# A change to a kernel

A Trainium2 kernel in raw Bass. Each change is traced through the code before it is run; then its result is given, and at the end why.

## The inputs

From the reference program:

~~~python
D_MODEL = 2048
BATCH = 1
SEQ = 512
DEPTH = 1
DEC_BATCH = 8
DEC_SEQ = 8
PAST_LEN = 2048
PAGE_SIZE = 128
N_HEADS = 8
QK_NOPE_DIM = 128
QK_ROPE_DIM = 64
V_HEAD_DIM = 128
Q_RANK = 512
KV_RANK = 256
MLA_WIDTH = N_HEADS * V_HEAD_DIM
MLA_SCALE = (QK_NOPE_DIM + QK_ROPE_DIM) ** -0.5
ROPE_THETA = 10000.0
Q_BLOCK = 128
POOL_GROUPS = 4
POOL_WINDOWS = (2, 4, 8, 16)
POOL_GROUP_DIM = 128
POOL_WIDTH = POOL_GROUPS * POOL_GROUP_DIM
POOL_STATE_LEN = 15
MEM_TOKENS = 256
MEM_HEADS = 4
MEM_HEAD_DIM = 128
MEM_WIDTH = MEM_HEADS * MEM_HEAD_DIM
D_MIX = MLA_WIDTH + POOL_WIDTH + MEM_WIDTH
D_IN = Q_RANK + KV_RANK + QK_ROPE_DIM + POOL_WIDTH + MEM_WIDTH + D_MIX
SPLIT_POINTS = (Q_RANK, Q_RANK + KV_RANK, Q_RANK + KV_RANK + QK_ROPE_DIM,
                Q_RANK + KV_RANK + QK_ROPE_DIM + POOL_WIDTH,
                Q_RANK + KV_RANK + QK_ROPE_DIM + POOL_WIDTH + MEM_WIDTH)
RMS_EPS = 1e-6
kernel_name = "hymba_mla_pool_memory_decode_step"
~~~

The reference program's inputs, by name, type and shape:

~~~text
x_prompt: float32 [1, 512, 2048]
x_sample: float32 [8, 8, 2048]
mem_prompt: float32 [1, 256, 2048]
cache_ckv: float32 [1, 160, 128, 256]
cache_krope: float32 [1, 160, 128, 64]
page_table: int32 [8, 16]
state_pool: float32 [1, 8, 15, 512]
cache_mem_k: float32 [1, 8, 256, 4, 128]
cache_mem_v: float32 [1, 8, 256, 4, 128]
attn_norm: float32 [1, 2048]
mem_norm: float32 [1, 2048]
w_in: float32 [1, 2048, 3904]
q_a_norm: float32 [1, 512]
w_q_b: float32 [1, 512, 8, 192]
kv_a_norm: float32 [1, 256]
w_k_b: float32 [1, 256, 8, 128]
w_v_b: float32 [1, 256, 8, 128]
w_pool: float32 [1, 4, 128, 128]
pool_scale: float32 [1, 512]
w_mem_kv: float32 [1, 2048, 1024]
w_out: float32 [1, 2048, 2048]
final_norm: float32 [2048]
~~~

## The kernel

This version passes the check below. Parts that the changes do not touch are left out, as marked.

~~~python
import math
from contextlib import ExitStack
import numpy as np
import concourse.bass as bass
from concourse import mybir
F32 = mybir.dt.float32
F32R = mybir.dt.float32r
I32 = mybir.dt.int32
ALU = mybir.AluOpType
ACT = mybir.ActivationFunctionType
AX = mybir.AxisListType.X
P = 128
D = 2048
SEQ = 512
DB, DS = 8, 8
NS = DB * DS
T = SEQ + NS
# ... lines 18 to 20 left out
PAST, PAGE = 2048, 128
NPAGE = PAST // PAGE
NH, NOPE, ROPE, DV = 8, 128, 64, 128
QR, KVR = 512, 256
KV = KVR + ROPE
SCALE = (NOPE + ROPE) ** -0.5
# ... lines 27 to 45 left out
def f32(ap):
    return ap.bitcast(F32)
# ... lines 48 to 59 left out
def place(nc, below, name, shape, dtype=F32):
    with nc.sbuf_tensor(f"{name}_below", [P, max(below, 4) // 4], F32):
        if below:
            with nc.sbuf_tensor(name, shape, dtype) as one:
                return one
    with nc.sbuf_tensor(name, shape, dtype) as one:
        return one
class Map:
    def __init__(self, nc, start):
        self.nc, self.at = nc, start
    def __call__(self, name, shape, dtype=F32):
        one = place(self.nc, self.at, name, shape, dtype)
        self.at += 4 * math.prod(shape[1:])
        return one
# ... lines 74 to 76 left out
    def sem(self, name):
        one = self.held.enter_context(self.nc.semaphore(name))
        self.used.append(one)
        return one
# ... lines 81 to 113 left out
    before = u - (HI if u < FIRST + SPL else SPL)
# ... lines 115 to 135 left out
FIRST_X, WARM = 2 * P, 12
ROUND_ROWS = ((1, 2), (3, 4), (), (5,), (6,), (), (), ())
def front_stage(nc, a, s):
    with ExitStack() as ctx:
        sem = s.sem
        xraw, xhi, xlo, gx = s.xraw, s.xhi, s.xlo, s.gx
        at = Map(nc, 0)
# ... lines 143 to 152 left out
        at = Map(nc, mem)
# ... lines 154 to 163 left out
        def by_seq(ap):
            return ap[:, UPAD + SEQ:ULEN].rearrange("p (b t) -> p b t", t=UEXT)
# ... lines 166 to 168 left out
        x_hi, m_hi, m_lo, gx_in, gx0_in, kv_raw = sem("p_xhi"), sem("p_mhi"), sem("p_mlo"), sem("p_gmem"), sem("p_gx"), sem("p_kvraw")
        m_chain, m_root, evac, evac_v, ident = sem("p_mchain"), sem("p_mroot"), sem("p_evac"), sem("p_evac_v"), sem("p_ident")
        tab, xn = sem("p_tables"), [sem("p_xn0"), sem("p_xn1")]
        x_lo, sq, chain, root = sem("p_xlo"), sem("p_sq"), sem("p_chain"), sem("p_root")
# ... lines 173 to 175 left out
        tail, tail_sb, st_in = sem("p_tail"), sem("p_tail_sb"), sem("p_state_in")
        x0_hi, x0_lo = sem("p_x0hi"), sem("p_x0lo")
# ... lines 178 to 192 left out
        with nc.Block() as block:
# ... lines 194 to 301 left out
            def _(act):
# ... lines 303 to 328 left out
                for c, (k0, k1) in enumerate(X_CHUNKS):
                    act.wait_ge(xt_landed[c], 16)
                    for k in range(k0, k1):
                        if k == 1:
# ... lines 333 to 341 stand in the diff
                            load_row(k - 12)
                        if k % KV_K == KV_K - 1 or k == KD - 1:
                            act.wait_ge(x_hi, k + 1)
                            part = unit_rows(k // KV_K)
                            act.activation(xs[:, part, 0:NS], f32(xhi[:, part, SEQ:T]), ACT.Copy).then_inc(xs_hi, 1)
# ... lines 347 to 396 left out
            def _(dve):
                n = [0]
                def link(ins):
                    n[0] += 1
                    ins.then_inc(chain, 1)
                    dve.wait_ge(chain, n[0])
# ... lines 403 to 408 left out
                dve.tensor_tensor(s.wlo[:, 0, 0:KV], s.wraw[:, 0, 0:KV], f32(hi_slot(s, 0)[:, 0:KV]), ALU.subtract).then_inc(w0_lo, 1)
                for k in range(KD):
                    if k == 1:
# ... lines 412 to 418 stand in the diff
                                                 in1=f32(xhi[:, k, cols]), op0=ALU.mult, op1=ALU.subtract).then_inc(lo_done, 1)
                    if k % KV_K == KV_K - 1 or k == KD - 1:
                        dve.wait_ge(x_lo, k + 1)
                        part = unit_rows(k // KV_K)
                        dve.tensor_copy(xs[:, part, NS:2 * NS], f32(xlo[:, part, SEQ:T])).then_inc(xs_lo, 1)
                def memory(k):
                    dve.wait_ge(m_hi, k + 1)
                    dve.scalar_tensor_tensor(out=mlo[:, k, :], in0=mraw[:, k, :], scalar=gmem[:, k:k + 1],
                                             in1=f32(mhi[:, k, :]), op0=ALU.mult, op1=ALU.subtract).then_inc(m_lo, 1)
                    split_lo(dve, s, mem_unit(k), mem_unit(k) + 1)
                def u_evac(g):
# ... lines 430 to 436 left out
                    dve.tensor_tensor(by_seq(U[:, g, :])[:, :, STATE:UEXT],
                                      acc[:, 1, SEQ - TH:TH].rearrange("p (b t) -> p b t", t=DS),
                                      rbc[:, 1, SEQ - TH:TH].rearrange("p (b t) -> p b t", t=DS), ALU.mult).then_inc(u_ready, 1)
                    dve.tensor_tensor(us[:, g, :], acc[:, 1, SEQ - TH:TH], rbc[:, 1, SEQ - TH:TH], ALU.mult).then_inc(u_ready, 1)
                for i in range(MIXED):
                    memory(2 * i)
                    if i == 2:
                        dve.wait_ge(root, 2)
                        rsqrt(dve, link, rx[:, 1, :], rx[:, 2, :], rx[:, 7, :], rx[:, 3, :])
# ... lines 446 to 456 stand in the diff
                        dve.wait_ge(kv_low, 1)
                        dve.tensor_tensor(s.kvn[0:NS, 4, :], kv_bank(4)[0:NS], th[0:NS, 0:KV], ALU.add).then_inc(kv_raw, 1)
                        for r in range(4):
                            dve.tensor_copy(s.kvn[:, r, :], kv_bank(r)).then_inc(kv_raw, 1)
# ... lines 461 to 533 left out
            def _(pe):
                def latents(u):
                    w = [[v[:, KV * kk:KV * kk + KV] for v in split_pair(s, u)] for kk in range(KV_K)]
                    for kk, k in enumerate(kv_rows(u)):
                        if k == 0:
                            pe.wait_ge(w0_hi, 1)
# ... lines 540 to 552 stand in the diff
                    for kk, k in enumerate(kv_rows(u)):
                        pe.matmul(kv_bank(4), xs[:, k, :], w[kk][0], start=k == 0, stop=False)
                        last = pe.matmul(kv_bank(4), xs[:, k, :], w[kk][1], start=False, stop=k == KD - 1)
                    last.then_inc(s.w_used, 1)
                def memory(k):
                    u = mem_unit(k)
                    pe.wait_ge(m_lo, k + 1)
                    wait_split(pe, s, u)
                    w = split_pair(s, u)
                    for i in range(2):
                        x = (mhi[:, k, P * i:P * i + P], mlo[:, k, P * i:P * i + P])
                        if k == 0 and i == 1:
                            pe.wait_ge(kv_raw, 1)
                        for j in range(2):
                            last = product(pe, m_acc(i, j), x, [v[:, MW * j:MW * j + MW] for v in w], k == 0, k == KD - 1)
                    last.then_inc(s.w_used, 1)
# ... lines 569 to 641 left out
PW = 2 * KVR + PAGE
KW = PW - KVR
KRING, VRING, HRING = 3, 3, 2
VLAG = 5
STEPS = 4 * DB + 6
KEYS = PAST + NS
HEAD_W = 6 * P
DENSE = 4 * (2 * TH + GT * T + T + RAW * SLOT + SPL * SLOT + KD * T + KD)
# ... lines 650 to 665 stand in the diff
        mx, st = at("s_max", [P, 8]), at("s_stat", [P, 8])
        kr_raw = at.at
        kraw = at("k_raw", [P, KRING, 4, KW])
        kr = at("kr_hl", [P, 2, 512], F32R)
        kth = at("kt_hi", [P, HRING, 2, 512], F32R)
        v_raw = at.at
# ... lines 672 to 689 stand in the diff
        assert at.at <= v_raw
        s.early = DENSE + kr_raw, DENSE + at.at
        at = Map(nc, kr_raw)
        s.wqr_lo = at("wqr_lo", [P, 4, NH * ROPE], F32R)
        at.at = kr_raw + 8 * NH * ROPE * 4
        s.wvb_lo, s.wqk_lo = at("wvb_lo", [P, 2, NH * DV], F32R), at("wqk_lo", [P, 2, HEAD_W], F32R)
        ps = lambda n, sh: ctx.enter_context(nc.psum_tensor(n, sh, F32))
# ... lines 697 to 702 stand in the diff
        qn_ps, qn_sb, lat_ps, lat_hi, lat_lo = sem("q_qnp"), sem("q_qns"), sem("q_latp"), sem("q_lathi"), sem("q_latlo")
        rope_ps, roped, qrt_ps, qrt_hi, qrt_lo = sem("q_ropep"), sem("q_roped"), sem("q_qrtp"), sem("q_qrthi"), sem("q_qrtlo")
        kt_ps, kt_sb, vs_done = sem("q_ktp"), sem("q_kts"), sem("q_vs")
        s.middle_sums = z[:, (2 * FEATS - 1) % 3, 0:TH]
        half, z_out, bent, gated = sem("f_half"), sem("f_zout"), sem("f_bent"), sem("f_gated")
# ... lines 708 to 714 stand in the diff
        pv, o_low, o_sb, ot_ps, ot_sb = sem("s_pv"), sem("s_olow"), sem("s_osb"), sem("s_otps"), sem("s_otsb")
        def by_seq(ap, par):
            return ap.rearrange("p (h b t) -> p b h t", h=NH, b=DB)[:, par::2, :, :]
# ... lines 718 to 723 stand in the diff
        def keys_t(t, n):
            return t[:, n % KRING, :, 0:KVR].rearrange("p j (c k) -> p j c k", c=2)
        def key_rope(t, n):
            return t[:, n % KRING, :, KVR:KW]
        def gate_slot(j):
            return (j - GATE[0] + GR) % GT
        with nc.Block() as block:
            @block.sync
            def _(sp):
# ... lines 733 to 775 left out
                refill(8, QPARTS)
                for n in range(STEPS):
                    if n + KRING < QUADS:
                        load_keys(n + KRING)
# ... lines 780 to 786 stand in the diff
                        sp.wait_ge(sc_ps, QUADS)
                        sp.dma_start(s.wqr[:], a["w_qr"]).then_inc(wqr_in, 16)
                        sp.dma_start(s.wvb[:], a["w_vb"]).then_inc(s.wvb_in, 16)
                        for h in range(2):
                            sp.dma_start(s.wqk[:, h, :], a["w_qk"][h]).then_inc(s.wqk_in[h], 16)
# ... lines 792 to 797 stand in the diff
                    for p in range(p0, p1):
                        if p % 2:
                            u = FIRST + p // 2 + SPL
                            split_hi(act, s, min(u, UNITS), min(u + 1, UNITS))
                def fill(p0, p1):
                    for p in range(p0, p1):
                        fill_units(p, p + 1)
                        fill_gates(p, p + 1)
# ... lines 806 to 825 left out
                def exps(b, part):
                    at = mine(b, 0)
                    e = sc[at, 1024 * part:(1024, KEYS)[part]]
                    act.activation(e, e, ACT.Exp, bias=st[at, 1:2], scale=SCALE, accum_out=st[at, 2 + part:3 + part]).then_inc(exped, 1)
                act.activation(sq[:, 0:3, new], s.zq[:, 0:3, new], ACT.Square).then_inc(squared, 1)
                act.activation(sq[:, 0:3, old], s.zq[:, 0:3, old], ACT.Square).then_inc(squared, 1)
# ... lines 832 to 851 stand in the diff
                fill(9, QPARTS)
                for n in range(STEPS):
# ... lines 854 to 856 left out
                    if n < QUADS:
                        act.wait_ge(sc_ps, n + 1)
# ... lines 859 to 867 stand in the diff
                    fill(p0, min(p0 + 1, p1))
                    if n == STEPS - 3:
                        act.wait_ge(wqr_in, 16)
                        act.activation(s.wqr_hi[:], s.wqr[:], ACT.Copy).then_inc(wqr_done, 1)
                    if q == 0 and 2 <= b <= DB + 1:
# ... lines 873 to 875 left out
                        act.activation(ol[:], p_o[NS:2 * NS, 0:KVR], ACT.Copy).then_inc(o_low, 1)
                    if q == 0 and 1 <= b <= DB:
                        act.wait_ge(pa_ps, b)
                        act.activation(pt[:, 0:8, 0:NS], p_p[:].rearrange("p (g r) -> p g r", g=8), ACT.Copy).then_inc(pt_hi, 1)
                    if q == 1 and 1 <= b <= DB:
                        act.wait_ge(pb_ps, b)
# ... lines 882 to 888 stand in the diff
                    m = n - VLAG + 1
# ... lines 890 to 897 left out
            def _(dve):
                n = [0]
                def link(ins):
                    n[0] += 1
                    ins.then_inc(chain, 1)
                    dve.wait_ge(chain, n[0])
                t = [0]
                def tlink(ins):
                    t[0] += 1
                    ins.then_inc(tchain, 1)
                    dve.wait_ge(tchain, t[0])
                def fill_sums(p0, p1):
                    for p in range(p0, p1):
                        j, hf = FRONT + p // 4, p % 2
                        if p % 4 == 1 and p >= 4 and j - 1 in GATE:
                            q = j - 1 - GATE[0]
                            g = gt[:, gate_slot(j - 1), :]
                            dve.wait_ge(bent, q + 1)
                            dve.scalar_tensor_tensor(out=g, in0=th[:], scalar=1.0, in1=g, op0=ALU.add, op1=ALU.mult).then_inc(gated, 1)
                        if p % 4 >= 2 and p < PARTS - 1:
                            if hf:
                                dve.wait_ge(s.w_used, FIRST + p // 2 + 1)
                            else:
                                dve.wait_ge(half, p // 4 + 1)
                            acc = z[:, (2 * j + hf) % 3, 0:TH]
                            if j in GATE:
                                q = j - GATE[0] + GR
                                if hf == 0:
                                    dve.wait_ge(s.spilled[q % GT], 16 * (q // GT))
                                dve.scalar_tensor_tensor(out=gt[:, q % GT, TH * hf:TH * hf + TH], in0=acc, scalar=0.5, in1=rbc[:, hf, :],
                                                         op0=ALU.mult, op1=ALU.mult).then_inc(z_out, 1)
                            else:
                                dve.tensor_tensor(s.qm[:, j - QM[0], TH * hf:TH * hf + TH], acc, rbc[:, hf, :], ALU.mult).then_inc(z_out, 1)
                def fill_units(p0, p1):
                    for p in range(p0, p1):
                        if p % 2:
                            u = FIRST + p // 2 + SPL
                            split_lo(dve, s, min(u, UNITS), min(u + 1, UNITS))
                def fill(p0, p1):
                    for p in range(p0, p1):
                        fill_sums(p, p + 1)
                        fill_units(p, p + 1)
                def keys_lo(n):
# ... lines 941 to 944 left out
                    dve.tensor_tensor(keys_t(klo, n), keys_t(kraw, n),
                                      f32(kth[:, n % 2, :, :]).rearrange("p c (j k) -> p j c k", j=4), ALU.subtract).then_inc(kt_lo, 1)
                def values_lo(m):
                    dve.wait_ge(v_hi, m + 1)
                    dve.tensor_tensor(vlo[:, m % VRING, :, :], vraw[:, m % VRING, :, :], f32(vh[:, m % HRING, :, :]),
                                      ALU.subtract).then_inc(v_lo, 1)
                dve.wait_ge(s.w_used, FIRST)
# ... lines 952 to 958 stand in the diff
                    dve.wait_ge(pre, 1)
                    dve.tensor_tensor(sq[:, 0, cols], sq[:, 0, cols], sq[:, 1, cols], ALU.add).then_inc(pre, 1)
                dve.wait_ge(summed, 1)
                link(dve.tensor_scalar(v[:, new], p_m[:, 0:NS], 1.0 / QR, EPS, ALU.mult, ALU.add))
                dve.wait_ge(rooted, 1)
                link(dve.reciprocal(r[:, new], root[:, new]))
                newton(dve, link, v[:, new], root[:, new], r[:, new])
                dve.wait_ge(tab, 48)
                for k in range(4):
                    dve.scalar_tensor_tensor(out=s.zq[:, k, new], in0=s.zq[:, k, new], scalar=gq[:, k:k + 1], in1=r[:, new],
# ... lines 969 to 979 stand in the diff
                for k in range(4):
# ... lines 981 to 998 stand in the diff
                dve.wait_ge(msk_in, 32)
                for n_ in range(STEPS):
# ... lines 1001 to 1003 left out
                    if n_ < QUADS:
# ... lines 1005 to 1008 left out
                        dve.tensor_tensor_reduce(out=sc[at, 512 * q:512 * q + 512], in0=p_s[at, n_ % 2, :],
                                                 in1=low[at, :], scale=1.0, scalar=-3.0e38, op0=ALU.add, op1=ALU.max,
                                                 accum_out=mx[at, q:q + 1]).then_inc(sc_sb, 1)
                    if q == 3 and b < DB:
                        dve.wait_ge(sc_sb, n_ + 1)
# ... lines 1014 to 1022 stand in the diff
                    p0, p1 = parts_by(n_), parts_by(n_ + 1)
                    if n_:
                        fill_units(min(parts_by(n_ - 1) + 1, p0), p0)
                    fill(p0, min(p0 + 1, p1))
                    if q == 0 and 2 <= b <= DB + 1:
                        dve.wait_ge(o_low, b - 1)
                        dve.wait_ge(inv, b - 1)
                        tlink(dve.tensor_tensor(ol[:], p_o[0:NS, 0:KVR], ol[:], ALU.add))
# ... lines 1031 to 1037 stand in the diff
                        dve.tensor_tensor(pt[:, 0:8, NS:2 * NS], p_p[:].rearrange("p (g r) -> p g r", g=8),
# ... lines 1039 to 1044 stand in the diff
                    if q == 1 and 1 <= b <= DB:
                        dve.wait_ge(pt_hi, 3 * b - 1)
                        dve.tensor_tensor(pt[:, 8:16, NS:2 * NS], p_p[:].rearrange("p (g r) -> p g r", g=8),
                                          f32(pt[:, 8:16, 0:NS]), ALU.subtract).then_inc(pt_lo, 1)
                        e = mine(b - 1, 0)
                        dve.wait_ge(exped, 2 * b)
# ... lines 1051 to 1064 left out
            def _(pe):
                def fill(p0, p1):
                    for p in range(p0, p1):
                        u, hf = FIRST + p // 2, p % 2
                        j, second = FRONT + p // 4, p % 4 >= 2
                        if hf == 0:
                            wait_split(pe, s, u)
                        g = 2 * (p // 4) + hf
                        if not second and g >= 3:
                            pe.wait_ge(z_out, g - 2)
                        w = split_pair(s, u)
                        for kk in range(8):
                            k = kk + 8 * second
                            last = product(pe, z[:, (2 * j + hf) % 3, 0:TH], [x[:, P * kk:P * kk + P] for x in w],
                                           (xhi[:, k, TH * hf:TH * hf + TH], xlo[:, k, TH * hf:TH * hf + TH]), k == 0, k == KD - 1)
                        if hf:
                            last.then_inc(s.w_used, 1)
                        elif second:
                            last.then_inc(half, 1)
# ... lines 1084 to 1093 left out
                pe.wait_ge(normed, 4)
                pe.wait_ge(w_in[0], 16)
                for h in range(NH):
                    for k in range(4):
                        last = pe.matmul(p_o[:, NS * h:NS * h + NS], wqn[:, k, NOPE * h:NOPE * h + NOPE],
# ... lines 1099 to 1108 stand in the diff
                pe.wait_ge(qn_sb, 1)
                pe.wait_ge(kt_sb, 2)
# ... lines 1111 to 1123 left out
                for n in range(STEPS):
                    b, q = divmod(n, 4)
                    p0, p1 = parts_by(n), parts_by(n + 1)
                    if n < QUADS:
# ... lines 1128 to 1132 left out
                        out = p_s[:, n % 2, :]
                        for c in range(2):
                            pe.matmul(out, ql[:, b, c, :], kth[:, n % 2, c, :], start=c == 0, stop=False)
# ... lines 1136 to 1154 stand in the diff
                    if q == 1 and 1 <= b <= DB:
                        pe.wait_ge(pt_lo, 3 * b - 2)
                        for g in range(8):
# ... lines 1158 to 1163 stand in the diff
                            pe.wait_ge(pt_lo, 3 * (m // 4) + 1)
                            if m:
                                pe.wait_ge(o_sb, m // 4)
                        if m % 4 >= 2:
                            pe.wait_ge(pt_lo, 3 * (m // 4) + m % 4)
                        pe.wait_ge(v_lo, m + 1)
                        for j in range(4):
                            g = 4 * (m % 4) + j
# ... lines 1172 to 1185 stand in the diff
                            pe.wait_ge(pt_lo, 3 * (b - 1))
                        for g in range(8):
                            last = pe.transpose(p_p[:, NS * g:NS * g + NS], sc[mine(b - 1, 0), P * g:P * g + P], s.ident[mine(b - 1, 0), mine(b - 1, 0)])
                        last.then_inc(pa_ps, 1)
                    fill(min(p0 + 1, p1), p1)
def rope_heads(dve, link, q, cos, sin, tmp, out, heads, roped):
    q1, q2 = q[:, :, 0:32], q[:, :, 32:64]
    c, sn = over_heads(cos, heads), over_heads(sin, heads)
    link(dve.tensor_tensor(tmp[0], q1, c, ALU.mult))
    link(dve.tensor_tensor(tmp[1], q2, sn, ALU.mult))
    link(dve.tensor_tensor(tmp[2], q1, sn, ALU.mult))
    link(dve.tensor_tensor(tmp[3], q2, c, ALU.mult))
    for o in (0, ROPE):
        dve.tensor_tensor(out[:, :, o:o + 32], tmp[0], tmp[1], ALU.subtract).then_inc(roped, 1)
        dve.tensor_tensor(out[:, :, o + 32:o + 64], tmp[2], tmp[3], ALU.add).then_inc(roped, 1)
# ... lines 1201 to 1225 left out
        at = lambda off, name, shape, dtype=F32R: place(nc, off, name, shape, dtype)
# ... lines 1227 to 1242 left out
def attention_stage(nc, a, s):
    with ExitStack() as ctx:
        sem = s.sem
        W = HEAD_W
        wr, wl = s.wqk, s.wqk_lo
        at = Map(nc, 0)
# ... lines 1249 to 1258 left out
        msk = at("causal", [P, SEQ])
# ... lines 1260 to 1262 left out
        at = Map(nc, s.early[1])
# ... lines 1264 to 1269 left out
        at = Map(nc, operands)
        qmh, qml = at("qm_hi", [P, MH, SEQ], F32R), s.qm_lo
        kmh, kml = at("km_hi", [P, MH, MT], F32R), at("km_lo", [P, MH, MT], F32R)
        at = Map(nc, s.early[0])
# ... lines 1274 to 1276 left out
        at = Map(nc, 0)
        qp, pp = at("q_pad", [P, 16 * QROW]), at("p_pad", [P, 2, 4 * MROW])
        gp, od = s.gp, s.od
        ps = lambda n, sh: ctx.enter_context(nc.psum_tensor(n, sh, F32))
        p_t, p_s, p_qk, p_o = ps("pa_t", [P, 2, 512]), ps("pa_s", [P, 3, 512]), ps("pa_qk", [P, 2, 512]), ps("pa_o", [P, 512])
        qm_out = sem("o_qmout")
        tab, msk_in, w_in = sem("o_tab"), sem("o_msk"), s.wqk_in
# ... lines 1284 to 1290 left out
        sc_ps, nmax, exped, inv, scaled = sem("a_scps"), sem("a_nmax"), sem("a_exp"), sem("a_inv"), sem("a_scaled")
# ... lines 1292 to 1376 left out
        with nc.Block() as block:
# ... lines 1378 to 1688 left out
            def _(dve):
# ... lines 1690 to 1744 left out
                def rope_low(i):
# ... lines 1746 to 1755 left out
                def maxima(h, i):
# ... lines 1757 to 1760 left out
                    dve.tensor_tensor_reduce(out=p_rows(h, i), in0=sc_rows(i, n), in1=msk[:, SEQ - n:SEQ],
                                             scale=-SCALE, scalar=3.0e38, op0=ALU.add, op1=ALU.min,
# ... lines 1763 to 1777 left out
                def link(ins):
                    n_chain[0] += 1
                    ins.then_inc(g_chain, 1)
                    dve.wait_ge(g_chain, n_chain[0])
# ... lines 1782 to 1794 left out
                def m_divide(n):
                    dve.wait_ge(m_exp, 4 * n + 4)
                    dve.reciprocal(mst[:, n % 2, 3, :], mst[:, n % 2, 2, :]).then_inc(m_inv, 1)
                    dve.wait_ge(m_inv, n + 1)
                    for i in range(4):
                        dve.tensor_scalar(m_probs(n)[:, i, :], m_probs(n)[:, i, :], mst[:, n % 2, 3, i:i + 1], None, ALU.mult).then_inc(m_div, 1)
# ... lines 1801 to 1890 left out
                turned(LASTH, 0)
# ... lines 1892 to 1899 stand in the diff
                m_turned(0)
                m_divide(1)
# ... lines 1902 to 1979 left out
            def _(pe):
# ... lines 1981 to 2031 left out
                def scores(h, i):
# ... lines 2033 to 2130 left out
                def g_value(g, b):
                    if b == 0:
                        pe.wait_ge(gt_hi, 2 * g + 2)
                        if g:
                            pe.wait_ge(gd_sb, g)
                    pe.wait_ge(u_in[4 + b], 16 * g + 16)
                    for m in range(2):
                        last = pe.matmul(p_d, pp[:, m, P * b:P * b + P], unit(8 * g + 4 + b)[:, MW * m:MW * m + MW],
                                         start=b == 0 and m == 0, stop=b == 3 and m == 1)
                    last.then_inc(u_used, 1)
# ... lines 2141 to 2233 left out
                turn(LASTH, 0)
                turn(LASTH, 1)
# ... lines 2236 to 2243 stand in the diff
                g_value(0, 2)
                m_value(0)
# ... lines 2246 to 2287 left out
        sem = s.sem
# ... lines 2289 to 2295 left out
        s.ident, s.ones = sb("ident", [P, P]), sb("ones", [P, P])
        s.xraw, s.xlo = place(nc, 0, "x_raw", [P, KD, T]), place(nc, 0, "x_lo", [P, KD, T], F32R)
# ... lines 2298 to 2400 left out
~~~

## The check

Each version is built for the chip and then run in the instruction-level simulator with its race detector on. The run must end, and the outputs must be finite and agree with the reference within bounds. A version can fail by a data race, a semaphore race, a deadlock, NaN or inf, wrong values, a read of memory that it has not written, or a refusal by the build. The simulator fills memory that was never written with NaN and refuses most reads of bytes that still belong to an earlier tile.

## Change 1, to the kernel above

~~~diff
--- before.py
+++ after.py
@@ -333,9 +333,9 @@
                             split_hi(act, s, 0, 1, KV)
                         elif k and k % KV_K == 0:
                             split_hi(act, s, k // KV_K, k // KV_K + 1)
-                        if k == 0:
-                            act.activation(xhi[:, 0, 0:FIRST_X], xraw[:, 0, 0:FIRST_X], ACT.Identity, scale=gx[:, 0:1]).then_inc(x0_hi, 1)
-                            act.activation(xhi[:, 0, FIRST_X:T], xraw[:, 0, FIRST_X:T], ACT.Identity, scale=gx[:, 0:1]).then_inc(x_hi, 1)
+                        if k < 2:
+                            act.activation(xhi[:, k, 0:FIRST_X], xraw[:, k, 0:FIRST_X], ACT.Identity, scale=gx[:, k:k + 1]).then_inc(x0_hi, 1)
+                            act.activation(xhi[:, k, FIRST_X:T], xraw[:, k, FIRST_X:T], ACT.Identity, scale=gx[:, k:k + 1]).then_inc(x_hi, 1)
                         else:
                             act.activation(xhi[:, k, :], xraw[:, k, :], ACT.Identity, scale=gx[:, k:k + 1]).then_inc(x_hi, 1)
                         if k in (12, 13):
@@ -412,7 +412,7 @@
                         split_lo(dve, s, 0, 1, KV)
                     elif k and k % KV_K == 0:
                         split_lo(dve, s, k // KV_K, k // KV_K + 1)
-                    parts = ((slice(0, FIRST_X), x0_hi, x0_lo), (slice(FIRST_X, T), x_hi, x_lo)) if k == 0 else ((slice(0, T), x_hi, x_lo),)
+                    parts = ((slice(0, FIRST_X), x0_hi, x0_lo), (slice(FIRST_X, T), x_hi, x_lo)) if k < 2 else ((slice(0, T), x_hi, x_lo),)
                     for cols, hi_done, lo_done in parts:
                         dve.wait_ge(hi_done, k + 1)
                         dve.scalar_tensor_tensor(out=xlo[:, k, cols], in0=xraw[:, k, cols], scalar=gx[:, k:k + 1],
@@ -446,11 +446,12 @@
                         dve.wait_ge(ident, 3)
                         for r in range(TT):
                             dve.tensor_scalar(wide[:, P * r:P * r + P], s.ident[:], rx[:, 3, r:r + 1], None, ALU.mult).then_inc(diag, 1)
+                    memory(2 * i + 1)
+                    if i == 2:
                         dve.wait_ge(kv_raw, TT)
                         for r in range(TT):
                             m = rows(r)
                             dve.tensor_scalar(s.kvn[0:m, r, :], s.kvn[0:m, r, :], rx[0:m, 3, r:r + 1], None, ALU.mult).then_inc(kv_z, 1)
-                    memory(2 * i + 1)
                     if i == 0:
                         dve.wait_ge(prep, 2)
                         dve.wait_ge(s.w_used, KV_UNITS)
@@ -540,13 +541,13 @@
                             pe.wait_ge(w0_lo, 1)
                         else:
                             wait_split(pe, s, u)
-                        if k:
+                        if k < 2:
+                            pe.wait_ge(x0_lo, k + 1)
+                        else:
                             pe.wait_ge(x_lo, k + 1)
-                        else:
-                            pe.wait_ge(x0_lo, 1)
                         for i in range(4):
-                            if k == 0 and P * i == FIRST_X:
-                                pe.wait_ge(x_lo, 1)
+                            if k < 2 and P * i == FIRST_X:
+                                pe.wait_ge(x_lo, k + 1)
                             product(pe, kv_bank(i), (xhi[:, k, P * i:P * i + P], xlo[:, k, P * i:P * i + P]), w[kk], k == 0, k == KD - 1)
                     pe.wait_ge(xs_hi, u + 1)
                     pe.wait_ge(xs_lo, u + 1)
@@ -650,16 +651,18 @@
 FIRST = BASE + 2 * FRONT
 QPARTS = 12
 PARTS = 4 * (FEATS - FRONT)
+LONG = (6, 14, 22, 30)
+assert QPARTS + STEPS + len(range(0, STEPS, 4)) + len(LONG) == PARTS
 def parts_by(n):
-    return QPARTS + (PARTS - QPARTS) * n // STEPS
+    return QPARTS + sum(1 + (m % 4 == 0 or m in LONG) for m in range(n))
 def middle_stage(nc, a, s):
     with ExitStack() as ctx:
         sem = s.sem
         xhi, xlo, rbc, gt, th = s.xhi, s.xlo, s.rbc, s.gt, s.th
         at = Map(nc, 0)
         ql, qrs = at("q_lat", [P, DB, 2, 2 * NS], F32R), at("q_rope", [P, DB, 2 * NS], F32R)
-        ckt_s, krt_s = at("ckt_s", [P, 2 * NS]), at("krt_s", [ROPE, NS])
-        vs_hi, vs_lo = at("vs_hi", [NS, KVR], F32R), at("vs_lo", [NS, KVR], F32R)
+        ckt_s, krt_s = at("ckt_s", [P, 2 * NS]), at("krt_s", [P, NS])
+        vs_hi, vs_lo = at("vs_hi", [P, KVR], F32R), at("vs_lo", [P, KVR], F32R)
         pages = at("pages", [1, DB * NPAGE], I32)
         msk = at("new_mask", [P, 2 * NS - DS])
         gq, cs, sn = at("g_q", [P, 4]), at("cos_s", [NS, 32]), at("sin_s", [NS, 32])
@@ -672,18 +675,23 @@
         vraw = at("v_raw", [P, VRING, 4, KVR])
         vh = at("v_hi", [P, HRING, 4, KVR], F32R)
         low = at("s_low", [P, 512])
-        sc = at("scores", [P, KEYS])
+        sc = at("scores", [P, KEYS + NS])
         pt = at("probs_t", [P, NPAGE + 1, 2 * NS], F32R)
         ol, inv_s = at("o_lat", [NS, KVR]), at("s_inv", [NS, 8])
-        ttmp = at("tail_tmp", [P, NS])
+        tails = s.zq[:, :, SEQ:T]
         klo = place(nc, kr_raw, "k_lo", [P, KRING, 4, KW], F32R)
         vlo = place(nc, v_raw, "v_lo", [P, VRING, 4, KVR], F32R)
         at = Map(nc, kr_raw + 2 * 4 * 4 * KW)
         sq, v, root, r = at("zq_sq", [P, 4, T]), at("qv", [P, T]), at("qroot", [P, T]), at("qr", [P, T])
         rt = place(nc, kr_raw + 2 * 4 * 4 * KW, "rope_tmp", [NS, 4, NH * 32])
+        zs, wqrh = at("zq_s", [P, 4, 2 * NS], F32R), place(nc, kr_raw + 2 * 4 * 4 * KW, "wqr_h", [P, 4, NH * ROPE], F32R)
+        rsum = place(nc, kr_raw + 2 * 4 * 4 * KW + 4 * 4 * NH * 32, "rope_sum", [NS, NH * ROPE])
         at = Map(nc, v_raw)
         wqn, wqr, wkt = at("wqn", [P, 4, NH * NOPE]), at("wqr", [P, 4, NH * ROPE]), at("wkt", [P, NH, KVR])
+        wqrl = place(nc, v_raw + 4 * 4 * NH * NOPE, "wqr_l", [P, 4, NH * ROPE], F32R)
         qn, qrt = at("qn_s", [P, NH * NS]), at("qr_tok", [NS, NH, 2 * ROPE])
+        at = Map(nc, v_raw)
+        qraw, rraw = at("q_raw", [P, 2, DB // 2, 2 * NS]), at("qr_raw", [P, DB // 2, 2 * NS])
         at = Map(nc, kr_raw)
         s.wqr, s.wqr_hi, s.wvb, s.wqk = (at("wqr_p", [P, 4, NH * ROPE]), at("wqr_hi", [P, 4, NH * ROPE], F32R),
                                          at("wvb_p", [P, 2, NH * DV]), at("wqk_raw", [P, 2, HEAD_W]))
@@ -697,6 +705,8 @@
         z, p_s, p_p, p_o, p_m = ps("z3", [P, 3, 512]), ps("ps_s", [P, 2, 512]), ps("ps_p", [P, 512]), ps("ps_o", [P, 512]), ps("ps_m", [P, 512])
         w_in, tab, pg_in, msk_in = [sem(f"q_w{i}") for i in range(3)], sem("q_tab"), sem("q_pages"), sem("s_mask")
         new, old = slice(SEQ, T), slice(0, SEQ)
+        zeros = sem("s_zeros")
+        rope_hi, rope_lo, rope_low = sem("q_ropehi"), sem("q_ropelo"), sem("q_ropelow")
         squared, summed, chain, rooted, normed = sem("q_sq"), sem("q_sum"), sem("q_chain"), sem("q_root"), sem("q_norm")
         zq_out = sem("q_zqout")
         varied, pre_new, pre_old = sem("q_var"), sem("q_prenew"), sem("q_preold")
@@ -708,7 +718,7 @@
         k_in, v_in = [sem(f"s_kin{i}") for i in range(KRING)], [sem(f"s_vin{i}") for i in range(VRING)]
         kt_hi, kt_lo, kr_lo, v_hi, v_lo = sem("s_kthi"), sem("s_ktlo"), sem("s_krlo"), sem("s_vhi"), sem("s_vlo")
         sc_ps, sc_low, sc_sb = sem("s_scps"), sem("s_sclow"), sem("s_scsb")
-        tail_ps, tail_low, tail_sb, tchain, exped = sem("s_tailps"), sem("s_taillow"), sem("s_tailsb"), sem("s_chain"), sem("s_exp")
+        tail_ps, tail_out, tail_sb, tchain, exped = sem("s_tailps"), sem("s_tailout"), sem("s_tailsb"), sem("s_chain"), sem("s_exp")
         nmax, inv = sem("s_nmax"), sem("s_inv")
         wqr_in, wqr_done = sem("o_wqrin"), sem("o_wqr")
         pa_ps, pb_ps, pc_ps, pt_hi, pt_lo = sem("s_paps"), sem("s_pbps"), sem("s_pcps"), sem("s_pthi"), sem("s_ptlo")
@@ -718,6 +728,8 @@
         def hl(ap, part, par):
             lo = NS * (part ^ par)
             return ap[:, par::2, lo:lo + NS].rearrange("p b (h t) -> p b h t", h=NH)
+        def pairs(ap, par):
+            return ap[:, :, NS * par:NS * par + NS].rearrange("p j (h t) -> p j h t", h=NH)
         def mine(b, part):
             lo = NS * ((b % 2) ^ part)
             return slice(lo, lo + NS)
@@ -780,7 +792,7 @@
                     m = n - 2
                     if 0 <= m < QUADS:
                         if m == 0:
-                            sp.wait_ge(sc_ps, 1)
+                            sp.wait_ge(tail_ps, 1)
                         load_values(m)
                     refill(parts_by(n), parts_by(n + 1))
                     if n == QUADS:
@@ -792,6 +804,12 @@
             @block.gpsimd
             def _(pool):
                 s.zero_old(pool)
+                pool.memset(krt_s[ROPE:P, :], 0.0).then_inc(zeros, 1)
+                pool.memset(f32(vs_hi[NS:P, :]), 0.0).then_inc(zeros, 1)
+                pool.memset(f32(vs_lo[NS:P, :]), 0.0).then_inc(zeros, 1)
+                pool.wait_ge(zeros, 3)
+                pool.wait_ge(lat_ps, 1)
+                pool.memset(sc[:, KEYS:KEYS + NS], 0.0).then_inc(zeros, 1)
             @block.scalar
             def _(act):
                 def fill_units(p0, p1):
@@ -832,20 +850,31 @@
                 act.wait_ge(zq_out, 1)
                 act.activation(sq[:, 3, new], s.zq[:, 3, new], ACT.Square).then_inc(squared, 1)
                 act.activation(sq[:, 3, old], s.zq[:, 3, old], ACT.Square).then_inc(squared, 1)
-                act.activation(vs_hi[:], s.kvn[0:NS, 4, 0:KVR], ACT.Copy).then_inc(vs_done, 1)
+                act.activation(vs_hi[0:NS, :], s.kvn[0:NS, 4, 0:KVR], ACT.Copy).then_inc(vs_done, 1)
                 act.wait_ge(chain, 1)
                 act.activation(root[:, new], v[:, new], ACT.Sqrt).then_inc(rooted, 1)
                 act.wait_ge(varied, 1)
                 act.activation(root[:, old], v[:, old], ACT.Sqrt).then_inc(rooted, 1)
-                fill(0, 8)
+                fill(0, 2)
+                act.wait_ge(normed, 4)
+                act.activation(zs[:, :, 0:NS], s.zq[:, :, new], ACT.Copy).then_inc(rope_hi, 1)
+                act.wait_ge(w_in[1], 16)
+                act.wait_ge(summed, 2)
+                act.activation(wqrh[:], wqr[:], ACT.Copy).then_inc(rope_hi, 1)
+                fill(2, 6)
+                act.wait_ge(rope_ps, 1)
+                act.activation(rsum[:], p_p[NS:2 * NS, :], ACT.Copy).then_inc(rope_low, 1)
+                fill(6, 8)
                 act.wait_ge(lat_ps, 1)
                 for c in range(2):
                     for par in range(2):
                         act.activation(hl(ql[:, :, c, :], 0, par), by_seq(p_s[:, c, :], par), ACT.Copy).then_inc(lat_hi, 1)
+                        act.activation(pairs(qraw[:, c, :, :], par), by_seq(p_s[:, c, :], par), ACT.Copy).then_inc(lat_hi, 1)
                 fill(8, 9)
                 act.wait_ge(qrt_ps, 1)
                 for par in range(2):
                     act.activation(hl(qrs[:], 0, par), by_seq(p_m[:], par), ACT.Copy).then_inc(qrt_hi, 1)
+                    act.activation(pairs(rraw[:], par), by_seq(p_m[:], par), ACT.Copy).then_inc(qrt_hi, 1)
                 act.wait_ge(normed, 8)
                 act.wait_ge(roped, 4)
                 keys_hi(0)
@@ -859,9 +888,9 @@
                         if n:
                             act.wait_ge(sc_sb, n)
                         act.activation(low[mine(b, 0), :], p_s[mine(b, 1), n % 2, :], ACT.Copy).then_inc(sc_low, 1)
-                    if q == 0 and b < DB:
-                        act.wait_ge(tail_ps, b + 1)
-                        act.activation(ttmp[mine(b, 0), :], p_m[mine(b, 1), 0:NS], ACT.Copy).then_inc(tail_low, 1)
+                    if n == 0:
+                        act.wait_ge(tail_ps, 1)
+                        act.activation(tails[:], p_m[:, 0:DB // 2 * NS].rearrange("p (j k) -> p j k", k=NS), ACT.Copy).then_inc(tail_out, 1)
                     p0, p1 = parts_by(n), parts_by(n + 1)
                     if n:
                         fill_units(min(parts_by(n - 1) + 1, p0), p0)
@@ -882,7 +911,7 @@
                         act.activation(pt[:, 8:16, 0:NS], p_p[:].rearrange("p (g r) -> p g r", g=8), ACT.Copy).then_inc(pt_hi, 1)
                     if q == 2 and 1 <= b <= DB:
                         act.wait_ge(pc_ps, b)
-                        act.activation(pt[0:NS, 16, 0:NS], p_m[0:NS, NS:2 * NS], ACT.Copy).then_inc(pt_hi, 1)
+                        act.activation(pt[:, 16, 0:NS], p_m[:, NS:2 * NS], ACT.Copy).then_inc(pt_hi, 1)
                     fill_gates(min(p0 + 1, p1), p1)
                     if n == STEPS - 1:
                         fill_units(min(p0 + 1, p1), p1)
@@ -952,7 +981,7 @@
                 dve.tensor_tensor(s.zq[:, 3, :].rearrange("p (a b) -> p a b", a=2), s.front_sums, rbc[:], ALU.mult).then_inc(zq_out, 1)
                 dve.wait_ge(kt_ps, 1)
                 dve.tensor_copy(ckt_s[:], p_s[:, 0, 0:2 * NS]).then_inc(kt_sb, 1)
-                dve.tensor_copy(krt_s[:], p_s[0:ROPE, 0, 2 * NS:3 * NS]).then_inc(kt_sb, 1)
+                dve.tensor_copy(krt_s[0:ROPE, :], p_s[0:ROPE, 0, 2 * NS:3 * NS]).then_inc(kt_sb, 1)
                 for n_, (cols, pre) in enumerate(((new, pre_new), (old, pre_old))):
                     dve.wait_ge(squared, n_ + 3)
                     dve.tensor_tensor(sq[:, 0:2, cols], sq[:, 0:2, cols], sq[:, 2:4, cols], ALU.add).then_inc(pre, 1)
@@ -969,11 +998,17 @@
                                              op0=ALU.mult, op1=ALU.mult).then_inc(normed, 1)
                 dve.wait_ge(summed, 2)
                 dve.tensor_scalar(v[:, old], p_p[:], 1.0 / QR, EPS, ALU.mult, ALU.add).then_inc(varied, 1)
-                fill(0, 4)
+                fill(0, 3)
+                fill_sums(3, 4)
+                dve.wait_ge(rope_hi, 1)
+                dve.tensor_tensor(zs[:, :, NS:2 * NS], s.zq[:, :, new], f32(zs[:, :, 0:NS]), ALU.subtract).then_inc(rope_lo, 1)
+                dve.wait_ge(rope_hi, 2)
+                dve.tensor_tensor(wqrl[:], wqr[:], f32(wqrh[:]), ALU.subtract).then_inc(rope_lo, 1)
+                fill_units(3, 4)
                 dve.wait_ge(qn_ps, 1)
                 dve.tensor_copy(qn[:], p_o[:]).then_inc(qn_sb, 1)
                 dve.wait_ge(vs_done, 1)
-                dve.tensor_tensor(vs_lo[:], s.kvn[0:NS, 4, 0:KVR], f32(vs_hi[:]), ALU.subtract).then_inc(vs_done, 1)
+                dve.tensor_tensor(vs_lo[0:NS, :], s.kvn[0:NS, 4, 0:KVR], f32(vs_hi[0:NS, :]), ALU.subtract).then_inc(vs_done, 1)
                 dve.wait_ge(rooted, 2)
                 link(dve.reciprocal(r[:, old], root[:, old]))
                 newton(dve, link, v[:, old], root[:, old], r[:, old])
@@ -981,18 +1016,19 @@
                     dve.scalar_tensor_tensor(out=s.zq[:, k, old], in0=s.zq[:, k, old], scalar=gq[:, k:k + 1], in1=r[:, old],
                                              op0=ALU.mult, op1=ALU.mult).then_inc(normed, 1)
                 fill(4, 6)
-                dve.wait_ge(rope_ps, 1)
-                rope_heads(dve, link, p_p[0:NS, :].rearrange("p (h c) -> p h c", h=NH), cs[:], sn[:],
+                dve.wait_ge(rope_low, 1)
+                link(dve.tensor_tensor(rsum[:], p_p[0:NS, :], rsum[:], ALU.add))
+                rope_heads(dve, link, rsum[:].rearrange("p (h c) -> p h c", h=NH), cs[:], sn[:],
                            [rt[:, j, :].rearrange("p (h c) -> p h c", h=NH) for j in range(4)], qrt[:], NH, roped)
                 fill(6, 8)
                 for c in range(2):
                     for par in range(2):
-                        dve.wait_ge(lat_hi, 2 * c + 2)
-                        dve.tensor_tensor(hl(ql[:, :, c, :], 1, par), by_seq(p_s[:, c, :], par), f32(hl(ql[:, :, c, :], 0, par)),
+                        dve.wait_ge(lat_hi, 4 * c + 2 * par + 2)
+                        dve.tensor_tensor(hl(ql[:, :, c, :], 1, par), pairs(qraw[:, c, :, :], par), f32(hl(ql[:, :, c, :], 0, par)),
                                           ALU.subtract).then_inc(lat_lo, 1)
                 for par in range(2):
-                    dve.wait_ge(qrt_hi, 2)
-                    dve.tensor_tensor(hl(qrs[:], 1, par), by_seq(p_m[:], par), f32(hl(qrs[:], 0, par)), ALU.subtract).then_inc(qrt_lo, 1)
+                    dve.wait_ge(qrt_hi, 2 * par + 2)
+                    dve.tensor_tensor(hl(qrs[:], 1, par), pairs(rraw[:], par), f32(hl(qrs[:], 0, par)), ALU.subtract).then_inc(qrt_lo, 1)
                 fill(8, 9)
                 keys_lo(0)
                 fill(9, QPARTS)
@@ -1014,9 +1050,8 @@
                         tlink(dve.reduce_max(st[at, 0:1], mx[at, 0:5], AX))
                         dve.tensor_scalar(st[at, 1:2], st[at, 0:1], -SCALE, None, ALU.mult).then_inc(nmax, 1)
                     if q == 0 and b < DB:
-                        dve.wait_ge(tail_low, b + 1)
-                        tlink(dve.tensor_tensor(ttmp[at, :], p_m[at, 0:NS], ttmp[at, :], ALU.add))
-                        dve.tensor_tensor_reduce(out=sc[at, PAST:KEYS], in0=ttmp[at, :], in1=msk[at, NS - DS - DS * b:2 * NS - DS - DS * b],
+                        dve.wait_ge(tail_out, 1)
+                        dve.tensor_tensor_reduce(out=sc[at, PAST:KEYS], in0=tails[at, b // 2, :], in1=msk[at, NS - DS - DS * b:2 * NS - DS - DS * b],
                                                  scale=1.0, scalar=-3.0e38, op0=ALU.add, op1=ALU.max,
                                                  accum_out=mx[at, 4:5]).then_inc(tail_sb, 1)
                         dve.wait_ge(tail_sb, b + 1)
@@ -1031,7 +1066,7 @@
                         dve.tensor_scalar(ol[:], ol[:], inv_s[:, b % 2:b % 2 + 1], None, ALU.mult).then_inc(o_sb, 1)
                     if q == 2 and 1 <= b <= DB:
                         dve.wait_ge(pt_hi, 3 * b)
-                        dve.tensor_tensor(pt[0:NS, 16, NS:2 * NS], p_m[0:NS, NS:2 * NS], f32(pt[0:NS, 16, 0:NS]),
+                        dve.tensor_tensor(pt[:, 16, NS:2 * NS], p_m[:, NS:2 * NS], f32(pt[:, 16, 0:NS]),
                                           ALU.subtract).then_inc(pt_lo, 1)
                     if q == 0 and 1 <= b <= DB:
                         dve.wait_ge(pt_hi, 3 * b - 2)
@@ -1039,6 +1074,8 @@
                                           f32(pt[:, 0:8, 0:NS]), ALU.subtract).then_inc(pt_lo, 1)
                     if q == 1 and 2 <= b <= DB + 1:
                         dve.wait_ge(ot_ps, b - 1)
+                        if b <= DB:
+                            dve.wait_ge(pc_ps, b)
                         for c in range(2):
                             dve.tensor_copy(s.olt[:, c, :, b - 2, :],
                                             p_m[:, NS * (2 + c):NS * (3 + c)].rearrange("p (h t) -> p h t", h=NH)).then_inc(ot_sb, 1)
@@ -1099,10 +1136,11 @@
                                          s.zq[:, k, SEQ:T], start=k == 0, stop=k == 3)
                 last.then_inc(qn_ps, 1)
                 fill(4, 6)
-                pe.wait_ge(w_in[1], 16)
+                pe.wait_ge(rope_lo, 2)
                 pe.wait_ge(varied, 1)
                 for k in range(4):
-                    last = pe.matmul(p_p[0:NS, :], s.zq[:, k, SEQ:T], wqr[:, k, :], start=k == 0, stop=k == 3)
+                    pe.matmul(p_p[:], zs[:, k, :], wqrh[:, k, :], start=k == 0, stop=False)
+                    last = pe.matmul(p_p[:], zs[:, k, :], wqrl[:, k, :], start=False, stop=k == 3)
                 last.then_inc(rope_ps, 1)
                 fill(6, 8)
                 pe.wait_ge(w_in[2], 16)
@@ -1136,19 +1174,19 @@
                             pe.matmul(out.rearrange("p (j k) -> p j k", j=4), ql[:, b, c, :],
                                       klo[:, n % KRING, :, P * c:P * c + P], start=False, stop=False)
                         pe.matmul(out, qrs[:, b, :], kr[:, n % 2, :], start=False, stop=True).then_inc(sc_ps, 1)
-                    if q == 0 and b < DB:
-                        if b >= 2:
-                            pe.wait_ge(pt_lo, 3 * (b - 1))
+                    if n == 0:
+                        pe.wait_ge(zeros, 1)
+                        for j in range(DB // 2):
+                            out = p_m[:, NS * j:NS * j + NS]
+                            for c in range(2):
+                                pe.matmul(out, qraw[:, c, j, :], ckt_s[:, NS * c:NS * c + NS], start=c == 0, stop=False)
+                            last = pe.matmul(out, rraw[:, j, :], krt_s[:], start=False, stop=True)
+                        last.then_inc(tail_ps, 1)
+                    fill(p0, min(p0 + 1, p1))
+                    if q == 1 and 2 <= b <= DB + 1:
+                        pe.wait_ge(o_sb, b - 1)
                         if b >= 3:
                             pe.wait_ge(ot_sb, 2 * (b - 2))
-                        for c in range(2):
-                            pe.matmul(p_m[:, 0:NS], f32(ql[:, b, c, :]), ckt_s[:, NS * c:NS * c + NS], start=c == 0, stop=False)
-                        pe.matmul(p_m[:, 0:NS], f32(qrs[0:ROPE, b, :]), krt_s[:], start=False, stop=True).then_inc(tail_ps, 1)
-                    fill(p0, min(p0 + 1, p1))
-                    if q == 1 and 1 <= b < DB:
-                        pe.wait_ge(tail_sb, b + 1)
-                    if q == 1 and 2 <= b <= DB + 1:
-                        pe.wait_ge(o_sb, b - 1)
                         for c in range(2):
                             last = pe.transpose(p_m[:, NS * (2 + c):NS * (3 + c)], ol[:, P * c:P * c + P], s.ident[0:NS, 0:NS])
                         last.then_inc(ot_ps, 1)
@@ -1158,6 +1196,13 @@
                             last = pe.transpose(p_p[:, NS * g:NS * g + NS], sc[mine(b - 1, 0), P * (8 + g):P * (9 + g)],
                                                 s.ident[mine(b - 1, 0), mine(b - 1, 0)])
                         last.then_inc(pb_ps, 1)
+                        if b == 1:
+                            pe.wait_ge(tail_out, 1)
+                            pe.wait_ge(zeros, 4)
+                        else:
+                            pe.wait_ge(ot_ps, b - 1)
+                        pe.transpose(p_m[:, NS:2 * NS], sc[mine(b - 1, 0), PAST:PAST + P],
+                                     s.ident[mine(b - 1, 0), mine(b - 1, 0)]).then_inc(pc_ps, 1)
                     m = n - VLAG
                     if 0 <= m < QUADS:
                         if m % 4 == 0:
@@ -1172,14 +1217,10 @@
                             pe.matmul(p_o[:, 0:KVR], pt[:, g, :], vh[:, m % HRING, j, :], start=g == 0, stop=False)
                             last = pe.matmul(p_o[:, 0:KVR], pt[:, g, :], vlo[:, m % VRING, j, :], start=False, stop=False)
                         if m % 4 == 3:
-                            pe.matmul(p_o[:, 0:KVR], pt[0:NS, 16, :], vs_hi[:], start=False, stop=False)
-                            last = pe.matmul(p_o[:, 0:KVR], pt[0:NS, 16, :], vs_lo[:], start=False, stop=True)
+                            pe.wait_ge(zeros, 3)
+                            pe.matmul(p_o[:, 0:KVR], pt[:, 16, :], vs_hi[:], start=False, stop=False)
+                            last = pe.matmul(p_o[:, 0:KVR], pt[:, 16, :], vs_lo[:], start=False, stop=True)
                         last.then_inc(pv, 1)
-                    if q == 2 and 1 <= b <= DB:
-                        if b >= 2:
-                            pe.wait_ge(ot_sb, 2 * (b - 1))
-                        pe.transpose(p_m[0:NS, NS:2 * NS], sc[mine(b - 1, 0), PAST:KEYS],
-                                     s.ident[mine(b - 1, 0), mine(b - 1, 0)]).then_inc(pc_ps, 1)
                     if q == 0 and 1 <= b <= DB:
                         pe.wait_ge(exped, 2 * b)
                         if b >= 2:
@@ -1892,8 +1933,8 @@
                 turned(LASTH, 1)
                 m_maxima(0)
                 turned(LASTH, 2)
+                m_divide(0)
                 gate(LASTH)
-                m_divide(0)
                 dve.wait_ge(zeroed, 1)
                 out_low(0)
                 m_maxima(1)
@@ -2236,8 +2277,8 @@
                 g_turn(0)
                 m_score(0)
                 turn(LASTH, 2)
+                g_value(0, 0)
                 values(LASTH)
-                g_value(0, 0)
                 m_score(1)
                 m_turn(0)
                 g_value(0, 1)
~~~

### Trace

1. Hunks in order.
 - ACT front: rows k = 0 and 1 of `xhi` are written in two column parts (`x0_hi`, `x_hi`).
 - DVE front: `xlo` parts follow for `k < 2`.
 - DVE front: `memory(2 * i + 1)` moves ahead of the `kv_z` scaling.
 - PE `latents`: waits on `x0_lo` and `x_lo`.
 - Middle schedule and SBUF: `parts_by`, `LONG`; taller `krt_s`, `vs_hi`, `vs_lo`; wider `sc`; `tails` replaces `ttmp`; new `zs`, `wqrh`, `rsum`, `wqrl`, `qraw`, `rraw`.
 - Semaphores `zeros`, `rope_hi`, `rope_lo`, `rope_low`, `tail_out`; helper `pairs`.
 - SP: `load_values(0)` waits on `tail_ps`. Pool: four memsets.
 - ACT/DVE/PE: split rope product in `p_p`; all tails computed at n = 0 in `p_m`; the `pc` transpose is 128 rows and moves to q == 1.
 - Attention: `m_divide(0)` ahead of `gate`, `g_value(0, 0)` ahead of `values`.

2. Front counts. ACT raises `x0_hi` to 1 then 2, and `x_hi` once per k. DVE waits `hi_done` at k + 1 for each part: k = 0 gives 1, k = 1 gives 2, and k = 2 uses `x_hi` at 3. PE at k = 1 waits `x0_lo` 2 for columns 0 to 255, then `x_lo` 2 at i = 2, since `P * i == FIRST_X` is 256. Row 15 waits `x_lo` 16. The `xs` copies still wait `x_hi`/`x_lo` at k + 1, which is the second part. All columns are covered.

3. Does the moved `memory(5)` starve `kv_raw`? DVE raises `kv_raw` in the i == 0 block, two trips earlier. `memory(5)` waits only `m_hi` 6 and its split. PE sees `m_lo` 6 earlier than before. No printed wait turns back.

4. `parts_by`. STEPS = 38, `range(0, 38, 4)` has 10 entries and LONG has 4, none a multiple of 4. 12 + 38 + 10 + 4 = 64, so `parts_by(0)` = 12, `parts_by(1)` = 14, `parts_by(38)` = 64. FEATS and FRONT are left out, so the assert's equality with PARTS rests on unseen constants. Each step has one or two parts, which the two `fill` calls cover.

5. Offsets from `kr_raw`, KW = 384. The scratch starts at 12288: `sq` 9216 bytes, `v`, `root`, `r` 6912, then `zs` at 28416 to 30464. `kraw` 18432 + `kr` 4096 + `kth` 8192 = 30720, so it fits. `wqrh` covers 12288 to 20480, over `sq`. Its writer waits `summed` 2, after both PE sums over `sq`. `rsum` covers 16384 to 18432, inside `wqrh`; ACT writes it after `rope_ps`, when PE has read `wqrh`. `rt` ends at 16384, so `rsum` and `rt` are disjoint. ACT writes `kr` and `kth` only after `roped` 4. The SP wait for key slot 2 is left out; `rt` already lay in that slot, and `rsum` is last read before `roped` as `rt` is.

6. Offsets from `v_raw`. `wqn` 16384, `wqr` to 24576, `wkt` to 32768, `qn` to 34816, `qrt` to 38912. `wqrl` sits exactly on `wqr`: an in-place elementwise subtract after `rope_hi` 2. `qraw` (4096) and `rraw` (2048) lie in `wqn`, whose last reader precedes `lat_ps`. `sc` starts at 22528; its pad is 30976 to 31232, inside `wkt`, and Pool waits `lat_ps` 1 before writing. `sc` grows 256 bytes and `ttmp` gives back 256.

7. Can `load_values(0)` destroy `qraw` early? DVE reads `qraw` and `rraw` before its last `qrt_lo`. PE reads them in the tail product, and its `last.then_inc(tail_ps, 1)` is what SP waits for at n = 2. The matmuls complete in program order on PE. Closed.

8. Rope deadlock? ACT: `fill(0, 2)`, `normed` 4, `zs`, `wqrh`, `fill(2, 6)`, `rope_ps`. DVE reaches `normed` 4 with no `fill` before it. It then runs `fill(0, 3)` and `fill_sums(3, 4)`, waits `rope_hi`, raises `rope_lo` to 2 and only then does `fill_units(3, 4)`. PE's `fill(4, 6)` precedes rope and needs `z_out` 1, given by DVE p = 2. ACT's p = 5 split needs an earlier unit's `w_used`; the slot rule gives `before = u - SPL`, unit FIRST + 2, which PE finishes in `fill(4, 6)`. No printed edge makes `rope_ps` need ACT's p = 6 or 7. The PE lines before `normed` are left out.

9. Rope values. `zs` holds hi in columns 0 to 63 and lo in 64 to 127, so `p_p` rows 0 to 63 and 64 to 127 sum to the product. ACT moves the upper half to `rsum`, and DVE adds after `rope_low`, linked. The two readers of the bank are ordered.

10. Latent counts. `lat_hi` rises twice per (c, par); DVE waits 2, 4, 6, 8 and reads SBUF copies. `qrt_hi` waits are 2 and 4. Shapes match: `by_seq` gives [P, 4, 8, 8], and so does `pairs`. Sequence 2j is in rows 0 to 63 of pair j, as `mine(b, 0)` expects.

11. Tail. Each product is [128, 64], four side by side in `p_m` columns 0 to 255. `rraw` rows 64 to 127 are a finite duplicate from `qrt`'s doubled head, and `krt_s` there is zero. PE waits `zeros` 1, the first memset: per the Trainium skill's GPSIMD page each core finishes its share of N before N+1 and an instruction completes when all cores have, so the first increment is `krt_s`. `tails` overwrites `zq` new columns after `tail_ps`; DVE's `zs` low read precedes `rope_lo`, hence PE, and the `qn` read is earlier on PE.

12. Are the padded rows written? `sc[:, KEYS:KEYS + NS]` by Pool, `zeros` 4 at b = 1; PAST + P = 2176 = KEYS + NS. `vs_hi` and `vs_lo` rows 64 up by Pool, `zeros` 3. The memsets use an f32 view of F32R tensors; zero is exact in either, and no printed rule refuses it.

13. `p_m` at q == 1. b = 2: PE needs `o_sb` 1, transposes o into columns 128 to 255, later the tail into 64 to 127. The previous tail readers are covered by `pt_lo` 3(b - 1), waited at q == 0. b = 3 adds `ot_sb` 2. DVE waits `ot_ps` b - 1 and `pc_ps` b before its copies, so no PE write runs under them. At b = 9 PE's `o_sb` 8 follows the `pv` that waited `pt_lo` 24. Progress: `pb_ps` needs `pt_lo` 3b - 2, given by DVE at q == 0, so `pc_ps` never waits on DVE's q == 1 work.

14. Can ACT and DVE read `p_m` together? The removed PE wait `ot_sb` 2(b - 1) used to put ACT's `pc` read after DVE's o copies. Now both hang on `pc_ps` b, and ACT's `sc_sb` n covers only the score reduce, earlier in DVE's step. At b = 8, n = 34, that wait is absent too. The PSUM page says reads against reads in one bank also collide, so this is a real opening on the chip. In time, DVE starts two short copies at `pc_ps`, while ACT still has the 512-column `p_p` copy, fills and the next step before its read. The accesses touch disjoint columns and write nothing there. It stays open but narrow.

15. Attention. `m_divide(0)` needs `m_exp` 4 after `m_score(0)`, which PE issues earlier; `g_value(0, 0)` needs `gt_hi` 2 after `g_turn(0)`, also earlier. ACT's order and the bank of `p_d` are left out.

16. Weighing. Counts, aliases, shapes and first writes close. The riskiest new access is `load_values(0)` over `qraw`, closed by `sp.wait_ge(tail_ps, 1)`. The unordered pair of reads in step 14 is the one residue, a possible bank conflict rather than a certain one. The forecast is a pass, with a bank conflict as the leading alternative.

Verdict before the run: it passes the check (chance of passing: 62 in 100).

### Result

The version failed with a data race.

~~~text
PsumBankConflict: PSUM bank conflict (core 0): Activation READ(ps_m) and the earlier DVE READ(ps_m) both use PSUM bank 7, partitions 0-31, and nothing orders them: the earlier instruction is DVE instruction #326 and engine Activation is only synchronized with DVE instructions through #322.
Prior Instruction I-6235 : DVE TensorCopy out=[dt.float32@o_lat_t_set+512:[[1024, 128], [64, 8], [1, 8]]] in=[dt.float32@ps_m_set+192:[[512, 128], [1, 64]]]  update:S[s_otsb]++1
Current Instruction I-5599 : ACT Activation wait:S[s_pcps]>=2 out=[dt.float32r@probs_t_set+2048:[[2176, 128], [1, 64]]] in=[dt.float32@ps_m_set+64:[[512, 128], [1, 64]], 0, 1, 0] func=ActivationFunctionType.Copy  update:S[s_pthi]++1
~~~

## Trying a fix

Step 14 found it: at b = 2 the ACT read of `ps_m` waits only `pc_ps` 2, leaving DVE #326, the o copy raising `s_otsb`, unordered. The repair can give ACT the lost `ot_sb` order; waiting there spares the moved transpose. Printed lines show no second such pair.

~~~diff
--- before.py
+++ after.py
@@ -911,4 +911,6 @@
                         act.activation(pt[:, 8:16, 0:NS], p_p[:].rearrange("p (g r) -> p g r", g=8), ACT.Copy).then_inc(pt_hi, 1)
                     if q == 2 and 1 <= b <= DB:
+                        if b >= 2:
+                            act.wait_ge(ot_sb, 2 * (b - 1))
                         act.wait_ge(pc_ps, b)
                         act.activation(pt[:, 16, 0:NS], p_m[:, NS:2 * NS], ACT.Copy).then_inc(pt_hi, 1)
~~~

Both o copies of trip b bring `ot_sb` to 2(b - 1), so the ACT read follows them. DVE makes them at q == 1 and needs nothing from ACT's q == 2 there, so no cycle appears. The next increments follow a PE wait for this same count, so the new wait has no semaphore race. No space is added. A fault hidden behind the first, likely in the attention reorder, is the main risk. Chance of passing: 80 in 100.

The patched version passed the check.

The run confirms the cause and the cure: ACT's read now has a real order behind DVE's two copies; the patched version was not run on a chip. The moved transpose stays. What is given up is the freedom of ACT's read to run before or beside those two copies. The forecast's fault in the attention reorder was a guess that rested on left-out lines, and none showed. The change's other hunks were not tested one by one.

## Why change 1 failed

The deciding rule is the Trainium skill's, on its PSUM page: accesses of two engines to one bank and quadrant must be ordered, two reads included.

Before the change PE issued the `pc` transpose at q == 2 behind `pe.wait_ge(ot_sb, 2 * (b - 1))`, so `pc_ps` carried DVE's order to ACT.

The page measures wrong data and `PSUM_COLLISION` when such reads overlap, so a chip is exposed.

The trace in hindsight. Step 14 had the fault in full, then weighed it by time ("DVE starts two short copies at `pc_ps`", "open but narrow"), and step 16 called the pair "a possible bank conflict rather than a certain one". That assumed that the check needs an actual overlap. The message asks only whether an order exists: "nothing orders them". The printed waits already showed none at b == 2, so the forecast should have been a failure by a PSUM bank conflict.

The remark that the accesses "touch disjoint columns and write nothing there" is no defence, since disjoint columns and reads against reads collide too. Step 13's "`pc_ps` never waits on DVE's q == 1 work" holds only within one trip: from b == 3 on, `pe.wait_ge(ot_sb, 2 * (b - 2))` stands ahead of the moved transpose and waits for the copies of the trip before. That order says nothing about the copies of the same trip.

The patched version passed, so no second fault showed.

To carry over. When a wait is removed or the instruction behind it moves earlier, list which other engines' PSUM accesses it ordered through the semaphore that instruction raises. An unordered pair of accesses by two different engines to one PSUM bank and quadrant is a failure however unlikely the overlap looks, reads included.
